# Start-up of the first FFN stage: delivery of the first pre-norm gain row and the order of the first matmul half

A Trainium2 kernel in raw Bass, reviewed for correctness before it was run.

## The reference

~~~python
import jax, jax.numpy as jnp
from jax import lax
import numpy as np
D_MODEL = 1024
BATCH = 1
SEQ = 512
DEPTH = 2
CHUNK = 64
Q_BLOCK = 128
D_FF = 2816
EPS = 1e-6
ROPE_BASE = 10000.0
ROPE_DIM = 32
MLA_HEADS = 8
MLA_Q_RANK = 256
MLA_KV_RANK = 128
MLA_NOPE = 64
MLA_ROPE = ROPE_DIM
MLA_V = 64
GLA_HEADS = 4
GLA_DK = 32
GLA_DV = 64
GLA_GATE_RANK = 16
GLA_TAU = 16.0
RET_HEADS = 4
RET_DK = ROPE_DIM
RET_DV = 64
MLA_WIDTH = MLA_HEADS * MLA_V
GLA_WIDTH = GLA_HEADS * GLA_DV
RET_WIDTH = RET_HEADS * RET_DV
MIX_WIDTH = MLA_WIDTH + GLA_WIDTH + RET_WIDTH
IN_SPLITS = (
    MLA_Q_RANK, MLA_KV_RANK, MLA_ROPE,
    GLA_HEADS * GLA_DK, GLA_HEADS * GLA_DK, GLA_WIDTH,
    GLA_GATE_RANK, GLA_WIDTH,
    RET_HEADS * RET_DK, RET_HEADS * RET_DK, RET_WIDTH,
    RET_WIDTH,
)
D_IN = sum(IN_SPLITS)
kernel_name = "hybrid_mla_gla_retention_macaron"
def rms_norm(x, g):
    xf = x.astype(jnp.float32)
    y = xf * lax.rsqrt(jnp.mean(xf * xf, axis=-1, keepdims=True) + EPS)
    return (y * g.astype(jnp.float32)).astype(x.dtype)
def swiglu(x, w_gate, w_up, w_down):
    return (jax.nn.silu(x @ w_gate) * (x @ w_up)) @ w_down
def rope_tables(positions):
    inv = ROPE_BASE ** (-jnp.arange(0, ROPE_DIM, 2, dtype=jnp.float32) / ROPE_DIM)
    ang = positions.astype(jnp.float32)[..., None] * inv
    return jnp.cos(ang), jnp.sin(ang)
def apply_rope(x, cos, sin):
    xf = x.astype(jnp.float32)
    x1, x2 = jnp.split(xf, 2, axis=-1)
    c, s = cos[:, :, None, :], sin[:, :, None, :]
    return jnp.concatenate([x1 * c - x2 * s, x1 * s + x2 * c], axis=-1).astype(x.dtype)
def block_causal_attention(q, k, v):
    B, S, H, Dq = q.shape
    Dv = v.shape[-1]
    nb = S // Q_BLOCK
    scale = Dq ** -0.5
    qb = jnp.moveaxis(q.reshape(B, nb, Q_BLOCK, H, Dq), 1, 0)
    q_chunk = (jnp.arange(S) // CHUNK).reshape(nb, Q_BLOCK)
    k_chunk = jnp.arange(S) // CHUNK
    def one_block(args):
        q_blk, qc = args
        s = jnp.einsum('bqhd,bkhd->bhqk', q_blk, k,
                       preferred_element_type=jnp.float32) * scale
        mask = k_chunk[None, :] <= qc[:, None]
        s = jnp.where(mask, s, jnp.finfo(jnp.float32).min)
        p = jax.nn.softmax(s, axis=-1).astype(v.dtype)
        return jnp.einsum('bhqk,bkhe->bqhe', p, v)
    out = lax.map(one_block, (qb, q_chunk))
    return jnp.moveaxis(out, 0, 1).reshape(B, S, H, Dv)
def chunk_state_scan(d_state, decay):
    def step(s, inp):
        ds, dec = inp
        return dec * s + ds, s
    s0 = jnp.zeros_like(d_state[:, 0])
    _, s_before = lax.scan(step, s0, (jnp.moveaxis(d_state, 1, 0), jnp.moveaxis(decay, 1, 0)))
    return jnp.moveaxis(s_before, 0, 1)
def gla_chunked(q, k, v, log_a):
    B, S, H, DK = q.shape
    DV = v.shape[-1]
    N, L = S // CHUNK, CHUNK
    r = lambda t: t.reshape(B, N, L, H, t.shape[-1]).astype(jnp.float32)
    q, k, v, g = r(q), r(k), r(v), r(log_a)
    b = jnp.cumsum(g, axis=2)
    b_last = b[:, :, -1]
    eb, enb = jnp.exp(b), jnp.exp(-b)
    q_fwd, k_fwd = q * eb, k * enb
    a_low = jnp.einsum('bnihd,bnjhd->bnhij', q_fwd, k_fwd)
    a_up = jnp.einsum('bnihd,bnjhd->bnhij', q * enb, k * eb)
    lower = jnp.tril(jnp.ones((L, L), dtype=bool))
    attn = jnp.where(lower, a_low, a_up)
    o_intra = jnp.einsum('bnhij,bnjhe->bnihe', attn, v)
    k_state = k * jnp.exp(b_last[:, :, None] - b)
    d_state = jnp.einsum('bnjhd,bnjhe->bnhde', k_state, v)
    s_before = chunk_state_scan(d_state, jnp.exp(b_last)[..., None])
    o_inter = jnp.einsum('bnihd,bnhde->bnihe', q_fwd, s_before)
    return (o_intra + o_inter).reshape(B, S, H, DV)
def retention_chunked(q, k, v):
    B, S, H, DK = q.shape
    DV = v.shape[-1]
    N, L = S // CHUNK, CHUNK
    r = lambda t: t.reshape(B, N, L, H, t.shape[-1]).astype(jnp.float32)
    q, k, v = r(q), r(k), r(v)
    log_gamma = jnp.log1p(-jnp.exp2(-5.0 - jnp.arange(H, dtype=jnp.float32)))
    idx = jnp.arange(L, dtype=jnp.float32)
    dist = jnp.abs(idx[:, None] - idx[None, :])
    decay_mat = jnp.exp(log_gamma[:, None, None] * dist)
    scores = jnp.einsum('bnihd,bnjhd->bnhij', q, k) * decay_mat
    o_intra = jnp.einsum('bnhij,bnjhe->bnihe', scores, v)
    q_dec = jnp.exp(log_gamma[None, :] * (idx[:, None] + 1.0))
    k_dec = jnp.exp(log_gamma[None, :] * (L - 1.0 - idx[:, None]))
    d_state = jnp.einsum('bnjhd,bnjhe,jh->bnhde', k, v, k_dec)
    chunk_dec = jnp.broadcast_to(jnp.exp(log_gamma * L)[None, None, :, None, None], (1, N, H, 1, 1))
    s_before = chunk_state_scan(d_state, chunk_dec)
    o_inter = jnp.einsum('bnihd,bnhde,ih->bnihe', q, s_before, q_dec)
    return (o_intra + o_inter).reshape(B, S, H, DV)
def hybrid_mixer(h, cos, sin, w_in, mla_q_norm_g, mla_w_q_up, mla_kv_norm_g, mla_w_kv_up,
                 gla_w_gate_up, gla_b_gate, gla_norm_g, ret_norm_g, w_out):
    B, S, _ = h.shape
    offsets = np.cumsum(IN_SPLITS)[:-1].tolist()
    (mq, mkv, mkr, gq, gk, gv, gg, gr, rq, rk, rv, rg) = jnp.split(h @ w_in, offsets, axis=-1)
    qh = (rms_norm(mq, mla_q_norm_g) @ mla_w_q_up).reshape(B, S, MLA_HEADS, MLA_NOPE + MLA_ROPE)
    q_pe = apply_rope(qh[..., MLA_NOPE:], cos, sin)
    kvh = (rms_norm(mkv, mla_kv_norm_g) @ mla_w_kv_up).reshape(B, S, MLA_HEADS, MLA_NOPE + MLA_V)
    k_pe = apply_rope(mkr[:, :, None, :], cos, sin)
    q_mla = jnp.concatenate([qh[..., :MLA_NOPE], q_pe], axis=-1)
    k_mla = jnp.concatenate([kvh[..., :MLA_NOPE],
                             jnp.broadcast_to(k_pe, (B, S, MLA_HEADS, MLA_ROPE))], axis=-1)
    o_mla = block_causal_attention(q_mla, k_mla, kvh[..., MLA_NOPE:]).reshape(B, S, MLA_WIDTH)
    g_q = gq.reshape(B, S, GLA_HEADS, GLA_DK) * (GLA_DK ** -0.5)
    g_k = gk.reshape(B, S, GLA_HEADS, GLA_DK)
    g_v = gv.reshape(B, S, GLA_HEADS, GLA_DV)
    log_a = jax.nn.log_sigmoid((gg @ gla_w_gate_up + gla_b_gate).astype(jnp.float32)) / GLA_TAU
    o_g = gla_chunked(g_q, g_k, g_v, log_a.reshape(B, S, GLA_HEADS, GLA_DK)).astype(h.dtype)
    o_gla = (rms_norm(o_g, gla_norm_g) * jax.nn.silu(gr.reshape(B, S, GLA_HEADS, GLA_DV))
             ).reshape(B, S, GLA_WIDTH)
    r_q = apply_rope(rq.reshape(B, S, RET_HEADS, RET_DK), cos, sin)
    r_k = apply_rope(rk.reshape(B, S, RET_HEADS, RET_DK), cos, sin) * (RET_DK ** -0.5)
    o_r = retention_chunked(r_q, r_k, rv.reshape(B, S, RET_HEADS, RET_DV)).astype(h.dtype)
    o_ret = (rms_norm(o_r, ret_norm_g) * jax.nn.silu(rg.reshape(B, S, RET_HEADS, RET_DV))
             ).reshape(B, S, RET_WIDTH)
    return jnp.concatenate([o_mla, o_gla, o_ret], axis=-1) @ w_out
def setup_inputs(seed: int = 0) -> dict:
    key = jax.random.key(seed)
    ks = jax.random.split(key, 24)
    f32 = jnp.float32
    nrm = lambda k, shape, fan_in: jax.random.normal(k, shape, f32) * (fan_in ** -0.5)
    gain = lambda k, n: 1.0 + 0.02 * jax.random.normal(k, (DEPTH, n), f32)
    x = jax.random.normal(ks[0], (BATCH, SEQ, D_MODEL), f32)
    offset = jax.random.randint(ks[1], (BATCH, 1), 0, SEQ, dtype=jnp.int32)
    positions = offset + jnp.arange(SEQ, dtype=jnp.int32)[None, :]
    return {
        "x": x,
        "positions": positions,
        "ffn1_pre_g": gain(ks[2], D_MODEL),
        "ffn1_post_g": gain(ks[3], D_MODEL),
        "ffn1_w_gate": nrm(ks[4], (DEPTH, D_MODEL, D_FF), D_MODEL),
        "ffn1_w_up": nrm(ks[5], (DEPTH, D_MODEL, D_FF), D_MODEL),
        "ffn1_w_down": nrm(ks[6], (DEPTH, D_FF, D_MODEL), D_FF),
        "mix_pre_g": gain(ks[7], D_MODEL),
        "mix_post_g": gain(ks[8], D_MODEL),
        "w_in": nrm(ks[9], (DEPTH, D_MODEL, D_IN), D_MODEL),
        "mla_q_norm_g": gain(ks[10], MLA_Q_RANK),
        "mla_w_q_up": nrm(ks[11], (DEPTH, MLA_Q_RANK, MLA_HEADS * (MLA_NOPE + MLA_ROPE)), MLA_Q_RANK),
        "mla_kv_norm_g": gain(ks[12], MLA_KV_RANK),
        "mla_w_kv_up": nrm(ks[13], (DEPTH, MLA_KV_RANK, MLA_HEADS * (MLA_NOPE + MLA_V)), MLA_KV_RANK),
        "gla_w_gate_up": nrm(ks[14], (DEPTH, GLA_GATE_RANK, GLA_HEADS * GLA_DK), GLA_GATE_RANK),
        "gla_b_gate": 0.1 * jax.random.normal(ks[15], (DEPTH, GLA_HEADS * GLA_DK), f32),
        "gla_norm_g": gain(ks[16], GLA_DV),
        "ret_norm_g": gain(ks[17], RET_DV),
        "w_out": nrm(ks[18], (DEPTH, MIX_WIDTH, D_MODEL), MIX_WIDTH),
        "ffn2_pre_g": gain(ks[19], D_MODEL),
        "ffn2_post_g": gain(ks[20], D_MODEL),
        "ffn2_w_gate": nrm(ks[21], (DEPTH, D_MODEL, D_FF), D_MODEL),
        "ffn2_w_up": nrm(ks[22], (DEPTH, D_MODEL, D_FF), D_MODEL),
        "ffn2_w_down": nrm(ks[23], (DEPTH, D_FF, D_MODEL), D_FF),
    }
def reference(x, positions, ffn1_pre_g, ffn1_post_g, ffn1_w_gate, ffn1_w_up, ffn1_w_down,
              mix_pre_g, mix_post_g, w_in, mla_q_norm_g, mla_w_q_up, mla_kv_norm_g, mla_w_kv_up,
              gla_w_gate_up, gla_b_gate, gla_norm_g, ret_norm_g, w_out,
              ffn2_pre_g, ffn2_post_g, ffn2_w_gate, ffn2_w_up, ffn2_w_down):
    cos, sin = rope_tables(positions)
    for l in range(DEPTH):
        f = swiglu(rms_norm(x, ffn1_pre_g[l]), ffn1_w_gate[l], ffn1_w_up[l], ffn1_w_down[l])
        x = x + 0.5 * rms_norm(f, ffn1_post_g[l])
        m = hybrid_mixer(rms_norm(x, mix_pre_g[l]), cos, sin, w_in[l],
                         mla_q_norm_g[l], mla_w_q_up[l], mla_kv_norm_g[l], mla_w_kv_up[l],
                         gla_w_gate_up[l], gla_b_gate[l], gla_norm_g[l], ret_norm_g[l], w_out[l])
        x = x + rms_norm(m, mix_post_g[l])
        f = swiglu(rms_norm(x, ffn2_pre_g[l]), ffn2_w_gate[l], ffn2_w_up[l], ffn2_w_down[l])
        x = x + 0.5 * rms_norm(f, ffn2_post_g[l])
    return x
_drawn_inputs = setup_inputs
def setup_inputs(seed=0):
    import zlib
    import numpy as np
    out = dict(_drawn_inputs(seed))
    spreads = {}
    factors = {'mla_q_norm_g': 8.0,
     'mla_kv_norm_g': 7.035,
     'gla_norm_g': 14.664,
     'ret_norm_g': 15.744,
     'ffn2_pre_g': 3.818,
     'ffn2_post_g': 5.538}
    for name, (base, spread) in spreads.items():
        noise = np.random.default_rng([zlib.crc32(name.encode()), seed]).standard_normal(out[name].shape)
        drawn = base * np.exp(spread * noise) if base else spread * noise
        out[name] = __import__('jax').numpy.asarray(drawn.astype(out[name].dtype))
    for name, factor in factors.items():
        out[name] = (out[name] * factor).astype(out[name].dtype)
    return out
~~~

## The kernel before

This version passed the check below.

Parts that the change does not touch are left out, as marked.

~~~python
from contextlib import ExitStack
import concourse.bass as bass
from concourse import mybir
ALU = mybir.AluOpType
ACT = mybir.ActivationFunctionType
F32 = mybir.dt.float32
F32R = mybir.dt.float32r
I32 = mybir.dt.int32
AX_X = mybir.AxisListType.X
P = 128
SEQ = 512
D = 1024
DT = D // P
DEPTH = 2
FF = 2816
FT = FF // P
CHUNK = 64
NCHUNK = SEQ // CHUNK
BLK = SEQ // P
EPS = 1e-6
TAU = 16.0
HEADS = 8
NOPE, ROPE, DV = 64, 32, 64
QK = NOPE + ROPE
QR, KVR = 256, 128
GH, DK = 4, 32
GV = GH * DV
GATE_RANK = 16
MASKED = -3.0e38
FFN_PAIRS = FT + FT // 2
IN_PAIRS, OUT_PAIRS = 8, 4
MIX_PAIRS = IN_PAIRS + OUT_PAIRS
PAIRS = 2 * FFN_PAIRS + MIX_PAIRS
SLAB = 8 * P
STAGES = 3 * DEPTH
NORMS = 2
SHARES = (0.5, 1.0, 0.5)
G_Q, G_KV, G_GLA, G_RET = 0, 2, 3, 4
GAINS = 5
C_ID = 0
C_TRI = C_ID + P
C_ROT = C_TRI + P
C_DEC = C_ROT + P
C_LOW = C_DEC + GH * P
C_QDEC = C_LOW + CHUNK
C_KDEC = C_QDEC + CHUNK
C_CDEC = C_KDEC + CHUNK
C_SIGN = C_CDEC + 1
C_TWICE = C_SIGN + 1
C_HSEL = C_TWICE + 64
C_INV = C_HSEL + 2
CONSTS = C_INV + 1
FFN_START = [4, 5, 6, 7, 0, 1, 2, 3]
ROUND_F = 6
FAST = range(3, FT)
HALF = SEQ // 2
KH = DT // 2
BLOCK = KH * P
SLOT_RING = (2, 1, 0)
SPLITS = FT // 2
MIX_START, MIX_REST = [0, 1, 6], [2, 3, 4, 5, 7]
TWO_PI = 6.283185307179586
# ... lines 63 to 65 left out
ROUND = 12582912.0
QK_BANK, LIN_BANKS, OUT_BANK = 0, (1, 6), 7
RING = (2, 3, 4, 5)
STEPS = HEADS * BLK
AHEAD = 3
LIN_STEP = 3
NORM_STEP = LIN_STEP + 3 * BLK
GATE_STEP = NORM_STEP + 5
# ... lines 74 to 88 left out
def hybrid_trunk(nc, x_in, positions, stream, gains_in, norm_gains, w_q_up, w_kv_up, w_gate_up, b_gate, consts, out):
    ctx = ExitStack()
    with ctx:
        def sb(name, shape, dt=F32, stack=ctx):
            return stack.enter_context(nc.sbuf_tensor(name, shape, dt))
        per_layer, ahead = {}, {}
        def sem(name, times, before=0):
            made = ctx.enter_context(nc.semaphore(name))
# ... lines 97 to 102 left out
        ps = ctx.enter_context(nc.psum_tensor("ps", [P, 8, 512], F32))
# ... lines 104 to 113 left out
        WH = sb("WH", [P, 2, 2 * SLAB], F32R)
        WL = sb("WL", [P, 2, 2 * SLAB], F32R)
# ... lines 116 to 145 left out
        with ExitStack() as hidden:
            h = sb("h", [P, FT, SEQ], F32, hidden)
            TH = sb("TH", [P, 4, KH, HALF], F32R, hidden)
            TL = sb("TL", [P, 4, KH, HALF], F32R, hidden)
# ... lines 150 to 165 left out
        with ExitStack() as summing:
            sb("t_head", [P, 2, SEQ], F32, summing)
            T = sb("T", [P, 4, KH, HALF], F32, summing)
# ... lines 169 to 202 left out
        low = const[:, C_LOW:C_LOW + CHUNK].bitcast(I32)
        q_dec = const[:, C_QDEC:C_QDEC + CHUNK]
        k_dec = const[:, C_KDEC:C_KDEC + CHUNK]
        chunk_dec = const[:, C_CDEC:C_CDEC + 1]
        sign = const[:, C_SIGN:C_SIGN + 1]
        twice = const[:, C_TWICE:C_TWICE + 2 * ROPE]
        head_sel = const[:, C_HSEL:C_HSEL + 2]
        inv_freq = const[:, C_INV:C_INV + 1]
        pair_out = (kt_gla, kt_ret)
        further = {3: W3, 4: W4, 5: W5}
        def wH(slot):
            return WH[:, slot, :] if slot < 2 else WH2[:] if slot == 2 else further[slot][:, 0, :]
        def wL(slot):
            return WL[:, slot, :] if slot < 2 else WL2[:] if slot == 2 else further[slot][:, 1, :]
        def held_h(t, n):
            return t[:].rearrange("p t k i -> p (t k i)")[:, n % 4 * 2 * SEQ:(n % 4 + 1) * 2 * SEQ]
        def block_of(t, b):
            return t[:, :, b * P:(b + 1) * P]
        def turned_block(b):
            return ps[:, 2 * b:2 * b + 2, :].rearrange("p a (j i) -> p (a j) i", i=P)
        landed = [sem(f"pair_landed{i}", 0) for i in range(2)]
        wH_ready = sem("wH_ready", 0)
        wL_ready = sem("wL_ready", 0)
        pair_done = sem("pair_done", 0)
        gains_landed = sem("gains_landed", 0)
        ident_landed = sem("ident_landed", 0)
        x_landed = [sem(f"x_landed{i}", 0) for i in range(BLK)]
        norm_g_landed = sem("norm_g_landed", 0)
        start_ready = sem("start_ready", 0)
        f_ready = sem("f_ready", 0)
        sum_f_ready = sem("sum_f_ready", 0)
        mean_f_ready = sem("mean_f_ready", 0)
        rstd_f_ready = sem("rstd_f_ready", 0)
        x_ready = sem("x_ready", 0)
        sum_x_ready = sem("sum_x_ready", 0)
        mean_x_ready = sem("mean_x_ready", 0)
        rstd_x_ready = sem("rstd_x_ready", 0)
        xn_ready = sem("xn_ready", 0)
        x_turned = sem("x_turned", 0)
        xH_ready = sem("xH_ready", 0)
        xL_ready = sem("xL_ready", 0)
        col_ready = sem("col_ready", NORMS)
        mean_ready = sem("mean_ready", NORMS)
        rstd_ready = sem("rstd_ready", NORMS)
        spread_ready = sem("spread_ready", NORMS)
        o_spread = sem("o_spread", 3)
        silu_ready = sem("silu_ready", 0)
        h_ready = sem("h_ready", 0)
        x_late_ready = sem("x_late_ready", 0)
        t3_made = sem("t3_made", 0)
        t1_part = sem("t1_part", 0)
        t1_made = sem("t1_made", 0)
        t2_made = sem("t2_made", 0)
        t4_part = sem("t4_part", 0)
        t4_made = sem("t4_made", 0)
# ... lines 258 to 320 left out
        gatedL_ready = sem("gatedL_ready", 4)
        headsH_ready = sem("headsH_ready", HEADS // 2)
        headsL_ready = sem("headsL_ready", HEADS // 2)
        vm_psum = sem("vm_psum", BLK)
        vm_kept = sem("vm_kept", BLK)
        q_psum = sem("q_psum", HEADS)
        q_kept = sem("q_kept", HEADS)
        q_ready = sem("q_ready", HEADS)
        k_psum = sem("k_psum", HEADS)
        k_kept = sem("k_kept", HEADS)
        kpe_psum = sem("kpe_psum", 1)
        kpe_copied = sem("kpe_copied", 2)
        scored = sem("scored", HEADS * BLK)
        top_ready = sem("top_ready", HEADS * BLK)
        exped = sem("exped", HEADS * BLK)
        turned = sem("turned", HEADS * BLK)
        turn_kept = sem("turn_kept", HEADS * BLK)
        valued = sem("valued", HEADS * BLK)
        head_kept = sem("head_kept", HEADS)
        heads_turned = sem("heads_turned", HEADS // 2)
        block = ctx.enter_context(nc.Block())
        @block.sync
        def _(sp):
            def load_pair(p):
                sp.dma_start(raw[:, p % 2, :], stream[p]).then_inc(landed[p % 2], 16)
            def load_norm_gains(k):
                for j, row in enumerate((2 * k, 2 * k + 1)):
                    if 0 < row < 2 * STAGES + 1:
                        sp.dma_start(norm_g[:, j, :], norm_gains[row].partition_broadcast(P)).then_inc(norm_g_landed, 16)
            sp.dma_start(x[:, 0, :], x_in[:, 0, :]).then_inc(x_landed[0], 16)
            load_norm_gains(0)
            sp.dma_start(ident[:], consts[:, C_ID:C_ID + P]).then_inc(ident_landed, 16)
            sp.dma_start(x[:, 1, :], x_in[:, 1, :]).then_inc(x_landed[1], 16)
            load_pair(0)
            for b in range(2, BLK):
                sp.dma_start(x[:, b, :], x_in[:, b, :]).then_inc(x_landed[b], 16)
            load_pair(1)
            sp.dma_start(gains_all[:], gains_in.rearrange("l p g -> p l g")).then_inc(gains_landed, 16)
            for stage in range(STAGES):
                base, pairs = first_pair_of(stage), MIX_PAIRS if stage % 3 == 1 else FFN_PAIRS
                for p in range(base, base + pairs):
                    if p < 2:
                        continue
                    sp.wait_ge(wH_ready, p - 1)
                    sp.wait_ge(wL_ready, p - 1)
                    if p == base + FT + 6:
                        sp.wait_ge(pair_done, base + FT + 2)
                        load_norm_gains(stage + 1)
                    load_pair(p)
                if stage % 3 == 1:
                    sp.wait_ge(q_psum, HEADS * (stage // 3 + 1))
                    sp.wait_ge(k_psum, HEADS * (stage // 3 + 1))
                    load_norm_gains(stage + 1)
            for b in range(BLK):
                sp.wait_ge(x_ready, BLK * (STAGES - 1) + b + 1)
                sp.dma_start(out[:, b, :], x[:, b, :]).then_inc(out_stored, 16)
            sp.wait_ge(out_stored, 16 * BLK)
        @block.tensor
        def _(pe):
            mm = nc.tensor.matmul
            pe.wait_ge(start_ready, 1)
            pe.wait_ge(ident_landed, 16)
            def three(dst, wh, wl, xh, xl, start, stop):
                mm(dst, wh, xh, start=start, stop=False)
                mm(dst, wh, xl, start=False, stop=False)
                return mm(dst, wl, xh, start=False, stop=stop)
            def wait_pair(p):
                pe.wait_ge(wH_ready, p + 1)
                pe.wait_ge(wL_ready, p + 1)
            def turn_block(stage, b):
                pe.wait_ge(xn_ready, BLK * stage + b + 1)
                for t in range(DT):
                    last = nc.tensor.transpose(ps[:, 2 * b + t // 4, t % 4 * P:(t % 4 + 1) * P],
                                               xn[:, b % 2, t * P:(t + 1) * P], ident[:])
                last.then_inc(x_turned, 1)
            def half_pair(slot, banks, half, widths, middle):
                tok = slice(half * SEQ // 2, (half + 1) * SEQ // 2)
                for k in range(DT):
                    if k in middle:
                        turn_block(*middle[k])
                    for j in range(2):
                        at = j * SLAB + k * P
                        last = three(ps[0:widths[j], banks[j], tok], wH(slot)[:, at:at + widths[j]],
                                     wL(slot)[:, at:at + widths[j]], xH[:, k, tok], xL[:, k, tok],
                                     k == 0, k == DT - 1)
                return last
            def enter(stage, base, widths=(P, P)):
                if stage == 0:
                    turn_block(0, 0)
                    turn_block(0, 1)
                wait_pair(base)
                pe.wait_ge(xH_ready, BLK * stage + 2)
                pe.wait_ge(xL_ready, BLK * stage + 2)
                lower = half_pair(2, (0, 1), 0, (P, P), {})
                if stage:
                    lower.then_inc(pair_done, 1)
                wait_pair(base + 1)
                half_pair(slot_of(stage, 1), (2, 3), 0, widths, {1: (stage, 2), 3: (stage, 3)})
                pe.wait_ge(xH_ready, BLK * stage + 4)
                pe.wait_ge(xL_ready, BLK * stage + 4)
                half_pair(2, (0, 1), 1, (P, P), {}).then_inc(pair_done, 1)
                half_pair(slot_of(stage, 1), (2, 3), 1, widths, {}).then_inc(pair_done, 1)
            for layer in range(DEPTH):
                due = counter(layer)
                def tiles_pair(p, slot, banks, middle=None):
                    wait_pair(p)
                    for k in range(DT):
                        if k == DT // 2 and middle is not None:
                            middle()
                        for j in range(2):
                            at = j * SLAB + k * P
                            last = three(ps[:, banks[j], :], wH(slot)[:, at:at + P], wL(slot)[:, at:at + P],
                                         xH[:, k, :], xL[:, k, :], k == 0, k == DT - 1)
                    last.then_inc(pair_done, 1)
                def down_tile(slot, d, held, first, last_pair):
                    b, half = divmod(d, 2)
                    tok = slice(b * P, (b + 1) * P)
                    for j in range(2):
                        cols = slice(j * SLAB + half * SEQ, j * SLAB + (half + 1) * SEQ)
                        h, l = held[j]
                        last = three(ps[:, d, :], h[:, tok], l[:, tok], wH(slot)[:, cols], wL(slot)[:, cols],
                                     first and j == 0, last_pair and j == 1)
                    return last
                def down_pair(p, slot, held, first, order=range(2 * BLK), emptied=None):
                    wait_pair(p)
                    for d in order:
                        if emptied is not None and d in (4, 0):
                            pe.wait_ge(h_ready, emptied - {2: 2, 4: 1, 0: 0}[d])
                        last = down_tile(slot, d, held, first, False)
                    last.then_inc(pair_done, 1)
                def last_pairs(stage, p, slots, held):
                    for b in range(BLK):
                        for n in range(3):
                            if b == 0:
                                wait_pair(p + n)
                            if b >= 2 and n == 1 and stage < STAGES - 1:
                                turn_block(stage + 1, b - 2)
                            for d in (2 * b, 2 * b + 1):
                                last = down_tile(slots[n], d, held[n], False, n == 2)
                                if n == 2:
                                    last.then_inc(f_ready, 1)
                                elif d == 2 * BLK - 1:
                                    last.then_inc(pair_done, 1)
                def product(dst, slot, j, xh, xl):
                    for k in range(KH):
                        at = j * BLOCK + k * P
                        last = three(dst, wH(slot)[:, at:at + P], wL(slot)[:, at:at + P], xh[:, k, :], xl[:, k, :],
                                     k == 0, k == KH - 1)
                    return last
                def seven(p, h_free, n, j, t_count):
                    b0 = j % 2 * 4
                    sums_at, rest_at = sums_slot(j), rest_slot(j)
                    early, late = slice(0, HALF), slice(HALF, SEQ)
                    pe.wait_ge(h_ready, h_free)
                    pe.wait_ge(sumsH_ready, n + 1)
                    pe.wait_ge(sumsL_ready, n + 1)
                    product(ps[:, b0, early], sums_at, 3, xH[:, 0:KH, early], xL[:, 0:KH, early]).then_inc(p1_done, 1)
                    pe.wait_ge(tL_ready, t_count + 3)
                    product(ps[:, b0 + 1, early], sums_at, 2, TH[:, 1], TL[:, 1]).then_inc(p6_done, 1)
# ... lines 480 to 485 left out
                    pe.wait_ge(u2_ready, n + 1)
                    product(ps[:, b0 + 1, late], rest_at, 0, xH[:, KH:DT, late], xL[:, KH:DT, late]).then_inc(p3_done, 1)
                    pe.wait_ge(u3_ready, n + 1)
                    product(ps[:, b0 + 2, late], rest_at, 1, xH[:, KH:DT, early], xL[:, KH:DT, early]).then_inc(pair_done, 1)
                def ffn(stage, f_stage, base):
                    n0, s0 = FT * f_stage, len(FAST) * f_stage
# ... lines 492 to 507 left out
                def mixer(stage, base):
# ... lines 509 to 554 left out
                    last.then_inc(spread_ready, 1)
                    mm(ps[:, 5, :], rot, rq[:], start=True, stop=True).then_inc(rot_ready, 1)
                    def rotate_rk():
                        pe.wait_ge(exp_ready, due(exp_ready, 3))
                        mm(ps[:, 7, :], rot, rk[:], start=True, stop=True).then_inc(rot_ready, 1)
                    pair(7, (2, 3), middle=rotate_rk)
                    pe.wait_ge(in_kept, due(in_kept, 10))
                    mm(ps[0:QK, 1, :], rot[NOPE:QK, 0:QK], krgg[NOPE:QK, :], start=True, stop=True).then_inc(rot_ready, 1)
                    pe.wait_ge(k_ready, due(k_ready, 3))
                    pe.wait_ge(latent_ready, due(latent_ready, 3))
# ... lines 565 to 571 left out
                    def make_values(b):
                        mm(ps[:, RING[b], :], ckv[:, b * P:(b + 1) * P],
                           wkv[:].rearrange("p (h c) -> p h c", h=HEADS)[:, :, NOPE:NOPE + DV],
                           start=True, stop=True).then_inc(vm_psum, 1)
                    def make_q(h):
                        if h >= 1:
# ... lines 578 to 584 left out
                    def make_k(h):
                        pe.wait_ge(q_kept, due(q_kept, h + 1))
                        pe.wait_ge(q_ready, due(q_ready, h + 1))
                        at = h * (NOPE + DV)
                        mm(ps[0:NOPE, QK_BANK, :], wkv[:, at:at + NOPE], ckv[:], start=True, stop=True).then_inc(k_psum, 1)
                    def state_parts(b):
                        if b:
# ... lines 592 to 637 left out
                    def linear_squares(t):
                        pe.wait_ge(o_sq, due(o_sq, t + 1))
                        for c in range(BLK):
                            last = mm(ps[:, LIN_BANKS[0], t * 8 + 2 * c:t * 8 + 2 * c + 2], sq[:, t % 2, c * P:(c + 1) * P],
                                      head_sel, start=True, stop=True)
                        last.then_inc(o_sq_used if t < 3 else col_ready, 1)
                    def linear_spread(t):
                        if t == 0:
# ... lines 646 to 648 left out
                        for c in range(BLK):
                            for h in range(2):
                                at = t * 8 + 2 * c + h
                                last = mm(ps[h * DV:(h + 1) * DV, LIN_BANKS[t % 2], c * P:(c + 1) * P],
                                          rstd[:, at:at + 1].broadcast_to([P, DV]), ident[:], start=True, stop=True)
                        last.then_inc(o_spread if t < 3 else spread_ready, 1)
                    def linear(n):
                        if n < LIN_STEP:
# ... lines 657 to 665 left out
                    def scores(m):
# ... lines 667 to 672 left out
                        mm(ps[:, RING[m % 4], 0:(b + 1) * P], qT[:, h % 2, b * P:(b + 1) * P],
                           kT[:, h % 2, 0:(b + 1) * P], start=True, stop=True).then_inc(scored, 1)
                    def turn(m):
                        pe.wait_ge(exped, due(exped, m + 1))
# ... lines 677 to 691 left out
                    def turn_heads(i, bank):
                        pe.wait_ge(head_kept, due(head_kept, 2 * i + 2))
                        if bank == QK_BANK:
                            pe.wait_ge(k_kept, due(k_kept, min(2 * i + 5, HEADS)))
                        for b in range(BLK):
                            last = nc.tensor.transpose(ps[:, bank, b * P:(b + 1) * P], pair_out[i % 2][:, b, :], ident[:])
# ... lines 698 to 705 left out
                    mm(ps[NOPE:P, LIN_BANKS[0], :], twice[NOPE:QK, :], krgg[NOPE:QK, :], start=True,
                       stop=True).then_inc(kpe_psum, 1)
                    make_k(0)
                    pe.wait_ge(kt_kept, due(kt_kept, 2))
# ... lines 710 to 750 left out
        def _(act):
            af = nc.scalar.activation
            steps = [0]
            for layer in range(DEPTH):
# ... lines 755 to 759 left out
                def high(p, m, raw_slot, slot, done):
                    act.wait_ge(landed[raw_slot], 16 * (m + 1))
                    act.wait_ge(pair_done, done)
                    af(wH(slot), raw[:, raw_slot, :], ACT.Copy).then_inc(wH_ready, 1)
                def high_at(base, i):
                    high(base + i, (base + i) // 2, (base + i) % 2, i % 2, base + i - 1)
                def high_next(stage, base, i):
# ... lines 767 to 771 left out
                    elif stage:
                        act.wait_ge(f_ready, 2 * BLK * (stage - 1) + (1 if i == 1 else 2 * BLK))
                    af(wH(slot_of(stage, i)), raw[:, (base + i) % 2, :], ACT.Copy).then_inc(wH_ready, 1)
                def square_f(stage, b):
                    for d in (2 * b, 2 * b + 1):
# ... lines 777 to 791 left out
                def high_x(stage, b):
                    act.wait_ge(x_turned, BLK * stage + b + 1)
                    af(block_of(xH, b), turned_block(b), ACT.Copy).then_inc(xH_ready, 1)
                def enter(stage, base):
                    if stage == 0:
# ... lines 797 to 807 left out
                    else:
# ... lines 809 to 822 left out
                        high_x(stage, 3)
                def hidden(n, p, banks, first=False):
                    act.wait_ge(pair_done, p + 1)
                    if not first:
# ... lines 827 to 831 left out
                def high_sums(n, j, raw_slot, free, count):
# ... lines 833 to 835 left out
                    af(wH(slot)[:, 0:3 * BLOCK], sums[:, 0:3].rearrange("p s i -> p (s i)"), ACT.Copy)
                    af(wH(slot)[:, 3 * BLOCK:4 * BLOCK], raw[:, raw_slot, 0:BLOCK], ACT.Copy).then_inc(sumsH_ready, 1)
                def high_rest(n, j, raw_slot, free, count):
                    act.wait_ge(free, count)
                    act.wait_ge(s4_made, n + 1)
                    slot = rest_slot(j)
                    af(wH(slot)[:, 0:BLOCK], sums[:, 3], ACT.Copy)
                    af(wH(slot)[:, BLOCK:3 * BLOCK], raw[:, raw_slot, BLOCK:3 * BLOCK], ACT.Copy).then_inc(wH_ready, 1)
                def split_high(f_stage, base, n):
                    act.wait_ge(h_ready, FT * f_stage + 2 * n + 2)
# ... lines 846 to 850 left out
                def ffn(stage, f_stage, base):
                    n0, s0 = FT * f_stage, len(FAST) * f_stage
                    enter(stage, base)
                    for b in (2, 3):
                        act.wait_ge(xL_ready, BLK * stage + b + 1)
                        af(x_late[:, :, (b - 2) * P:(b - 1) * P], turned_block(b), ACT.Copy).then_inc(x_late_ready, 1)
                    high_t(2, t3_made, f_stage + 1)
# ... lines 858 to 864 left out
                    hidden(n0 + 2, base + 2, (4, 5))
                    def fast(i, j, more=True):
                        f, n = ROUND_F * i + 3 + j, s0 + ROUND_F * i + j
                        act.wait_ge(p1_done, n + 1)
# ... lines 869 to 894 left out
                def mixer(stage, base):
# ... lines 896 to 969 left out
                    def keep_heads(i, bank):
                        act.wait_ge(heads_turned, due(heads_turned, i + 1))
                        af(xH[:, i, :], ps[:, bank, :], ACT.Copy).then_inc(headsH_ready, 1)
                    def linear(n):
                        if LIN_STEP <= n < NORM_STEP:
# ... lines 975 to 995 left out
                        elif GATE_STEP + 2 <= n < GATE_STEP + 6:
                            t = n - GATE_STEP - 2
                            act.wait_ge(o_gated, due(o_gated, t + 1))
                            af(xH[:, 4 + t, :], heads[:, t, :], ACT.Copy).then_inc(gatedH_ready, 1)
                    for n, b in enumerate((2, 3, 0, 1)):
                        if b == 0:
# ... lines 1002 to 1014 left out
                    for n in range(STEPS):
                        h, b = divmod(n, BLK)
                        keep_turn(n)
                        if h and h % 2 == 0 and b == 3:
                            keep_heads(h // 2 - 1, QK_BANK)
                        if h + 2 < HEADS and b == 1:
                            keep_q(h + 2)
                        if h + 2 < HEADS and b == 2:
                            keep_k(h + 2)
                        linear(n)
# ... lines 1025 to 1034 left out
            for b in range(BLK):
                square_f(STAGES, b)
        @block.vector
        def _(dve):
            tt, ts, stt = nc.vector.tensor_tensor, nc.vector.tensor_scalar, nc.vector.scalar_tensor_tensor
            steps = [0]
            nc.vector.memset(ones[:], 1.0)
            nc.vector.memset(ones_row[:], 1.0)
            nc.vector.memset(minus_half[:], -0.5).then_inc(start_ready, 1)
            for layer in range(DEPTH):
                due = counter(layer)
                def link(instruction):
                    steps[0] += 1
                    instruction.then_inc(dve_step, 1)
                    dve.wait_ge(dve_step, due(dve_step, steps[0]))
                def lows(p, raw_slot, slot):
                    dve.wait_ge(wH_ready, p + 1)
                    tt(wL(slot), raw[:, raw_slot, :], wH(slot).bitcast(F32), ALU.subtract).then_inc(wL_ready, 1)
                def low_at(stage, base, i):
                    lows(base + i, (base + i) % 2, slot_of(stage, i))
                def low_half(base, i, j):
                    if j == 0:
                        dve.wait_ge(wH_ready, base + i + 1)
                    half = slice(j * SLAB, (j + 1) * SLAB)
                    last = tt(WL[:, i % 2, half], raw[:, (base + i) % 2, half], WH[:, i % 2, half].bitcast(F32),
                              ALU.subtract)
                    if j:
                        last.then_inc(wL_ready, 1)
                def average_f(stage, b):
                    share = SHARES[(stage - 1) % 3]
                    dve.wait_ge(sum_f_ready, 2 * BLK * (stage - 1) + 2 * b + 2)
                    stt(mean_f[:, b:b + 1], sum_f[:, 2 * b:2 * b + 1], EPS / (share * share), sum_f[:, 2 * b + 1:2 * b + 2],
                        ALU.add, ALU.add).then_inc(mean_f_ready, 1)
                def residual(stage, b):
                    if b == 0:
                        dve.wait_ge(norm_g_landed, 16 * min(2 * stage + 1, 2 * STAGES))
                    dve.wait_ge(rstd_f_ready, BLK * (stage - 1) + b + 1)
                    dve.wait_ge(x_ready, BLK * (stage - 1) + b)
                    link(stt(step[:].rearrange("p (a i) -> p a i", a=2), ps[:, 2 * b:2 * b + 2, :], rstd_f[:, b:b + 1],
                             norm_g[:, 0, :].rearrange("p (a i) -> p a i", a=2), ALU.mult, ALU.mult))
                    tt(x[:, b, :], x[:, b, :], step[:], ALU.add).then_inc(x_ready, 1)
                def average_x(stage, b):
                    dve.wait_ge(sum_x_ready, BLK * stage + b + 1)
                    ts(mean_x[:, b:b + 1], sum_x[:, b:b + 1], EPS, None, ALU.add).then_inc(mean_x_ready, 1)
                def normed(stage, b):
                    if stage == 0 and b == 0:
                        dve.wait_ge(norm_g_landed, 16)
                    dve.wait_ge(rstd_x_ready, BLK * stage + b + 1)
                    if b >= 2:
                        dve.wait_ge(x_turned, BLK * stage + b - 1)
                    stt(xn[:, b % 2, :], x[:, b, :], rstd_x[:, b:b + 1], norm_g[:, 1, :], ALU.mult,
                        ALU.mult).then_inc(xn_ready, 1)
                def low_x(stage, b):
                    dve.wait_ge(xH_ready, BLK * stage + b + 1)
                    tt(block_of(xL, b), turned_block(b), block_of(xH, b).bitcast(F32), ALU.subtract).then_inc(xL_ready, 1)
                def enter(stage, base):
                    if stage == 0:
                        average_x(0, 0)
                        average_x(0, 1)
                        normed(0, 0)
                        normed(0, 1)
                        low_at(stage, base, 0)
                        low_x(0, 0)
                        low_x(0, 1)
                        average_x(0, 2)
                        average_x(0, 3)
                        low_at(stage, base, 1)
                        normed(0, 2)
                        normed(0, 3)
                    else:
                        low_at(stage, base, 0)
                        average_f(stage, 0)
                        residual(stage, 0)
                        low_at(stage, base, 1)
                        average_x(stage, 0)
                        normed(stage, 0)
                        average_f(stage, 1)
                        residual(stage, 1)
                        average_x(stage, 1)
                        normed(stage, 1)
                        low_x(stage, 0)
                        average_f(stage, 2)
                        residual(stage, 2)
                        average_x(stage, 2)
                        low_x(stage, 1)
                        normed(stage, 2)
                        average_f(stage, 3)
                        residual(stage, 3)
                        average_x(stage, 3)
                        normed(stage, 3)
                    low_x(stage, 2)
                    low_x(stage, 3)
                    low_at(stage, base, 2)
                def hidden(n, f, banks):
                    dve.wait_ge(silu_ready, n + 1)
                    tt(h[:, f, :], gate_sum[:], ps[:, banks[1], :], ALU.mult).then_inc(h_ready, 1)
                def make_t31(f_stage):
                    dve.wait_ge(x_late_ready, 2 * f_stage + 2)
                    tt(T[:, 2], x_late[:, KH:DT, :], x_late[:, 0:KH, :], ALU.subtract).then_inc(t3_made, 1)
                    tt(T[:, 0], x_late[:, 0:KH, :], xH[:, 0:KH, 0:HALF].bitcast(F32),
                       ALU.subtract).then_inc(t1_part, 1)
                    dve.wait_ge(t1_part, f_stage + 1)
                    tt(T[:, 0], T[:, 0], xL[:, 0:KH, 0:HALF].bitcast(F32),
                       ALU.subtract).then_inc(t1_made, 1)
                def low_t(f_stage, t, nth, used=None):
# ... lines 1140 to 1143 left out
                def low_sums(n, j, raw_slot):
                    slot = sums_slot(j)
                    dve.wait_ge(sumsH_ready, n + 1)
                    tt(wL(slot)[:, 0:3 * BLOCK], sums[:, 0:3].rearrange("p s i -> p (s i)"),
                       wH(slot)[:, 0:3 * BLOCK].bitcast(F32), ALU.subtract)
                    tt(wL(slot)[:, 3 * BLOCK:4 * BLOCK], raw[:, raw_slot, 0:BLOCK],
                       wH(slot)[:, 3 * BLOCK:4 * BLOCK].bitcast(F32), ALU.subtract).then_inc(sumsL_ready, 1)
                def low_rest(p, j, raw_slot):
                    slot = rest_slot(j)
                    dve.wait_ge(wH_ready, p + 1)
                    tt(wL(slot)[:, 0:BLOCK], sums[:, 3], wH(slot)[:, 0:BLOCK].bitcast(F32), ALU.subtract)
                    tt(wL(slot)[:, BLOCK:3 * BLOCK], raw[:, raw_slot, BLOCK:3 * BLOCK],
                       wH(slot)[:, BLOCK:3 * BLOCK].bitcast(F32), ALU.subtract).then_inc(wL_ready, 1)
                def split_low(f_stage, n):
                    dve.wait_ge(hH_ready, SPLITS * f_stage + n + 1)
                    tt(held_h(TL, n), h[:, 2 * n:2 * n + 2, :].rearrange("p f i -> p (f i)"),
                       held_h(TH, n).bitcast(F32), ALU.subtract).then_inc(hL_ready, 1)
                def ffn(stage, f_stage, base):
# ... lines 1162 to 1173 left out
                    hidden(n0 + 2, 2, (4, 5))
                    def fast(i, j, more=True):
                        f, n = ROUND_F * i + 3 + j, s0 + ROUND_F * i + j
                        b0 = j % 2 * 4
# ... lines 1178 to 1222 left out
                def mixer(stage, base):
# ... lines 1224 to 1240 left out
                    for c in (C1, C2, C3):
                        link(stt(sin[:], cos[:], -c, sin[:], ALU.mult, ALU.add))
                    ts(sin[:], sin[:], 3.1415925, -3.1415925, ALU.min, ALU.max).then_inc(angle_ready, 1)
                    dve.wait_ge(pair_done, base + 3)
                    ts(gq, ps[:, 4, :], DK ** -0.5, None, ALU.mult).then_inc(in_kept, 1)
# ... lines 1246 to 1258 left out
                    dve.wait_ge(soft_ready, due(soft_ready, 1))
                    stt(zg[:], ps[:, 7, :], 0.0, kf[:], ALU.min, ALU.subtract).then_inc(log_ready, 1)
                    low_at(stage, base, 6)
                    dve.wait_ge(cum_ready, due(cum_ready, 1))
# ... lines 1263 to 1265 left out
                    for j in range(2):
                        stt(mq[:, j, :], mq[:, j, :], gains_all[:, layer, G_Q + j:G_Q + j + 1], ps[:, 6, :], ALU.mult,
                            ALU.mult).then_inc(latent_ready, 1)
                    stt(ckv[:], ckv[:], gains_all[:, layer, G_KV:G_KV + 1], ps[:, 4, :], ALU.mult, ALU.mult).then_inc(latent_ready, 1)
                    dve.wait_ge(exp_ready, due(exp_ready, 3))
                    tt(kf[:], gk[:], enb[:], ALU.mult).then_inc(k_ready, 1)
# ... lines 1272 to 1416 left out
        def _(pool):
# ... lines 1418 to 1433 left out
            for layer in range(DEPTH):
# ... lines 1435 to 1440 left out
                def ffn(stage, f_stage, base):
                    s0 = len(FAST) * f_stage
                    def make_sums(i, j, first=False):
                        n = s0 + ROUND_F * i + j
                        r = raw[:, (base + 3 + j) % 2]
# ... lines 1446 to 1455 left out
                        if not first:
                            pool.wait_ge(wL_ready, base + 3 + ROUND_F * i + j)
                        sub(sums[:, 3], a12, sums[:, 2], ALU.subtract).then_inc(s4_made, 1)
                    enter(stage)
# ... lines 1460 to 1598 left out
def kernel(**inputs):
# ... lines 1600 to 1604 left out
    args = {k: nc.dram_tensor(k, v.shape, mybir.dt.from_np(v.dtype), kind="ExternalInput").ap()
            for k, v in arrays.items()}
    out = nc.dram_tensor("out", (P, BLK, D), F32, kind="ExternalOutput").ap()
# ... lines 1608 to 1612 left out
~~~

## The change

The change shortens the time before the tensor engine does useful work in stage 0. The first pre-norm gain row is loaded once into partition 0 and spread to all partitions by a ones-row matmul into PSUM banks 6 and 7, in place of a DMA that broadcasts it to 128 partitions. The first half-pair of stage 0 is split into three passes (high weights by high x, low weights by high x, high weights by low x), so each pass waits only for the operands it needs. The vector engine also normalises blocks 2 and 3 before it splits the second weight pair.

~~~diff
--- before.py
+++ after.py
@@ -226,8 +226,10 @@
         pair_done = sem("pair_done", 0)
         gains_landed = sem("gains_landed", 0)
         ident_landed = sem("ident_landed", 0)
         x_landed = [sem(f"x_landed{i}", 0) for i in range(BLK)]
+        row_landed = sem("row_landed", 0)
+        row_spread = sem("row_spread", 0)
         norm_g_landed = sem("norm_g_landed", 0)
         start_ready = sem("start_ready", 0)
         f_ready = sem("f_ready", 0)
         sum_f_ready = sem("sum_f_ready", 0)
@@ -344,12 +346,12 @@
             def load_pair(p):
                 sp.dma_start(raw[:, p % 2, :], stream[p]).then_inc(landed[p % 2], 16)
             def load_norm_gains(k):
                 for j, row in enumerate((2 * k, 2 * k + 1)):
-                    if 0 < row < 2 * STAGES + 1:
+                    if 1 < row < 2 * STAGES + 1:
                         sp.dma_start(norm_g[:, j, :], norm_gains[row].partition_broadcast(P)).then_inc(norm_g_landed, 16)
             sp.dma_start(x[:, 0, :], x_in[:, 0, :]).then_inc(x_landed[0], 16)
-            load_norm_gains(0)
+            sp.dma_start(norm_g[0:1, 1, :], norm_gains[1:2]).then_inc(row_landed, 16)
             sp.dma_start(ident[:], consts[:, C_ID:C_ID + P]).then_inc(ident_landed, 16)
             sp.dma_start(x[:, 1, :], x_in[:, 1, :]).then_inc(x_landed[1], 16)
             load_pair(0)
             for b in range(2, BLK):
@@ -378,8 +380,12 @@
         @block.tensor
         def _(pe):
             mm = nc.tensor.matmul
             pe.wait_ge(start_ready, 1)
+            pe.wait_ge(row_landed, 16)
+            for a in range(2):
+                last = mm(ps[:, 6 + a, :], ones_row[0:1, :], norm_g[0:1, 1, a * SEQ:(a + 1) * SEQ], start=True, stop=True)
+            last.then_inc(row_spread, 1)
             pe.wait_ge(ident_landed, 16)
             def three(dst, wh, wl, xh, xl, start, stop):
                 mm(dst, wh, xh, start=start, stop=False)
                 mm(dst, wh, xl, start=False, stop=False)
@@ -403,17 +409,32 @@
                         last = three(ps[0:widths[j], banks[j], tok], wH(slot)[:, at:at + widths[j]],
                                      wL(slot)[:, at:at + widths[j]], xH[:, k, tok], xL[:, k, tok],
                                      k == 0, k == DT - 1)
                 return last
+            def first_half(base):
+                tok = slice(0, SEQ // 2)
+                def part(w, xs, start, stop):
+                    for k in range(DT):
+                        for j in range(2):
+                            at = j * SLAB + k * P
+                            mm(ps[:, j, tok], w[:, at:at + P], xs[:, k, tok], start=start and k == 0, stop=stop and k == DT - 1)
+                pe.wait_ge(wH_ready, base + 1)
+                pe.wait_ge(xH_ready, 2)
+                part(wH(2), xH, True, False)
+                pe.wait_ge(wL_ready, base + 1)
+                part(wL(2), xH, False, False)
+                pe.wait_ge(xL_ready, 2)
+                part(wH(2), xL, False, True)
             def enter(stage, base, widths=(P, P)):
                 if stage == 0:
                     turn_block(0, 0)
                     turn_block(0, 1)
-                wait_pair(base)
-                pe.wait_ge(xH_ready, BLK * stage + 2)
-                pe.wait_ge(xL_ready, BLK * stage + 2)
-                lower = half_pair(2, (0, 1), 0, (P, P), {})
-                if stage:
+                    first_half(base)
+                else:
+                    wait_pair(base)
+                    pe.wait_ge(xH_ready, BLK * stage + 2)
+                    pe.wait_ge(xL_ready, BLK * stage + 2)
+                    lower = half_pair(2, (0, 1), 0, (P, P), {})
                     lower.then_inc(pair_done, 1)
                 wait_pair(base + 1)
                 half_pair(slot_of(stage, 1), (2, 3), 0, widths, {1: (stage, 2), 3: (stage, 3)})
                 pe.wait_ge(xH_ready, BLK * stage + 4)
@@ -1066,9 +1087,9 @@
                     stt(mean_f[:, b:b + 1], sum_f[:, 2 * b:2 * b + 1], EPS / (share * share), sum_f[:, 2 * b + 1:2 * b + 2],
                         ALU.add, ALU.add).then_inc(mean_f_ready, 1)
                 def residual(stage, b):
                     if b == 0:
-                        dve.wait_ge(norm_g_landed, 16 * min(2 * stage + 1, 2 * STAGES))
+                        dve.wait_ge(norm_g_landed, 16 * min(2 * stage, 2 * STAGES - 1))
                     dve.wait_ge(rstd_f_ready, BLK * (stage - 1) + b + 1)
                     dve.wait_ge(x_ready, BLK * (stage - 1) + b)
                     link(stt(step[:].rearrange("p (a i) -> p a i", a=2), ps[:, 2 * b:2 * b + 2, :], rstd_f[:, b:b + 1],
                              norm_g[:, 0, :].rearrange("p (a i) -> p a i", a=2), ALU.mult, ALU.mult))
@@ -1077,14 +1098,18 @@
                     dve.wait_ge(sum_x_ready, BLK * stage + b + 1)
                     ts(mean_x[:, b:b + 1], sum_x[:, b:b + 1], EPS, None, ALU.add).then_inc(mean_x_ready, 1)
                 def normed(stage, b):
                     if stage == 0 and b == 0:
-                        dve.wait_ge(norm_g_landed, 16)
+                        dve.wait_ge(row_spread, 1)
                     dve.wait_ge(rstd_x_ready, BLK * stage + b + 1)
                     if b >= 2:
                         dve.wait_ge(x_turned, BLK * stage + b - 1)
-                    stt(xn[:, b % 2, :], x[:, b, :], rstd_x[:, b:b + 1], norm_g[:, 1, :], ALU.mult,
-                        ALU.mult).then_inc(xn_ready, 1)
+                    if stage == 0:
+                        stt(xn[:, b % 2, :].rearrange("p (a i) -> p a i", a=2), x[:, b, :].rearrange("p (a i) -> p a i", a=2),
+                            rstd_x[:, b:b + 1], ps[:, 6:8, :], ALU.mult, ALU.mult).then_inc(xn_ready, 1)
+                    else:
+                        stt(xn[:, b % 2, :], x[:, b, :], rstd_x[:, b:b + 1], norm_g[:, 1, :], ALU.mult,
+                            ALU.mult).then_inc(xn_ready, 1)
                 def low_x(stage, b):
                     dve.wait_ge(xH_ready, BLK * stage + b + 1)
                     tt(block_of(xL, b), turned_block(b), block_of(xH, b).bitcast(F32), ALU.subtract).then_inc(xL_ready, 1)
                 def enter(stage, base):
@@ -1097,11 +1122,11 @@
                         low_x(0, 0)
                         low_x(0, 1)
                         average_x(0, 2)
                         average_x(0, 3)
-                        low_at(stage, base, 1)
                         normed(0, 2)
                         normed(0, 3)
+                        low_at(stage, base, 1)
                     else:
                         low_at(stage, base, 0)
                         average_f(stage, 0)
                         residual(stage, 0)
~~~

## The check

The check is the build for the chip, then a run in the instruction-level simulator with its race detector on. The run must end, and the outputs must be finite and agree with the reference within bounds. The ways it can end:

A. it passes
B. a data race: two accesses to the same memory (SBUF, PSUM or DRAM) that nothing orders, a PSUM bank conflict among them
C. a semaphore race: a wait that different increments can meet, or an increment or clear that is not ordered with a wait and can change what the wait sees
D. deadlock or hang: instructions wait on each other for ever, whether the build finds the cycle, the simulator stops, or the run times out
E. NaN or inf turns up in an output or on the way
F. wrong values: finite, but they differ from the reference by more than the check allows
G. a read of memory that was never written or still holds another tile's data, or an access out of bounds
H. the build refuses the kernel: no space, an operand or instruction that the hardware rules do not allow, or a check of the builder such as low-precision accumulation
I. the chip stops the program with an error

## The review, before the run

**Banks 0 and 1 at the start of stage 0 (least trusted).** `turn_block(0, 0)` transposes x block 0 into `ps[:, 2 * b + t // 4, ...]`, which for b = 0 is banks 0 and 1. Two engines then read that block. ACT does so in `high_x(0, 0)`. DVE does so in `low_x(0, 0)`: `tt(block_of(xL, b), turned_block(b), ...)`, where `turned_block(0)` is `ps[:, 0:2, :]`.

The old `enter` waited for `xH_ready >= 2` and `xL_ready >= 2` before any matmul of the half-pair. The `xL_ready` wait therefore guarded two things: the `xL` operand, and the release of banks 0 and 1 by their last reader.

The new `first_half` waits only for `wH_ready >= 1` and `xH_ready >= 2`. It then runs `part(wH(2), xH, True, False)`, which writes `ps[:, j, tok]` for j = 0, 1 and columns 0..255. The `xL_ready` wait comes two passes later.

Does anything else order `low_x(0, 0)` before that write?
- `wH_ready` and `xH_ready` are ACT increments. `low_x(0, 0)` itself waits for `xH_ready >= 1`, so it runs after ACT's first copy and in parallel with the second.
- On DVE, `low_at(stage, base, 0)` comes before `low_x(0, 0)`, so even `wL_ready >= 1` does not cover the read. That wait also follows the first pass.
- In the shown code, `high_x` waits only for `x_turned`, which PE increments. Nothing from `low_x` returns to ACT before `xH_ready` reaches 2.

So the PE write of banks 0 and 1 and the DVE read of the same bytes are unordered. The PSUM page of the Trainium skill also makes simultaneous access by two engines to one bank and quadrant a collision. If PE wins, `xL` of block 0 becomes a partial product minus `xH`. That value error comes after the race.

**Banks 2 and 3.** `low_x(0, 1)` reads them. The next half-pair writes them only after `first_half` has waited for `xL_ready >= 2`. Safe.

**Banks 6 and 7.** PE writes the spread gains and increments `row_spread`; DVE waits for it in `normed(0, 0)`. The next writer is `turn_block(0, 3)`, which waits for `xn_ready >= 4`, after all four reads. Safe.

**`norm_g` row.** SP loads `norm_g[0:1, 1, :]` and PE waits for `row_landed` 16. `load_norm_gains(1)` overwrites it only after a `pair_done` wait, which PE reaches after the spread. Safe.

**`norm_g_landed` counts.** The DMAs are now 2 for each k = 1..5 and 1 for k = 6, which makes 11. The wait `16 * min(2 * stage, 2 * STAGES - 1)` gives 32 at stage 1, 160 at stage 5 and 176 at stage 6. Correct.

**Order on DVE.** `normed(0, 2)` and `normed(0, 3)` need `x_turned` 1 and 2. PE supplies both before it needs pair 1. Moving `low_at(stage, base, 1)` later makes no cycle.

**Shapes.** Each spread matmul is K = 1, N = 512 fp32, one bank. `normed` views `xn` and `x` as `[P, 2, 512]` against `ps[:, 6:8, :]`, with one PSUM tensor input. The declaration of `ones_row` is not shown, so a shape or dtype refusal keeps a small chance. Its memset comes before the `start_ready` increment.

**Accumulation.** Each bank gets one start at k = 0 of the first pass and one stop at k = 7 of the third. The two groups lie in different banks. The sum has the same terms in another order, which is harmless. `pair_done` was not incremented here in stage 0 before, and still is not.

**Semaphores.** The two new ones each have one producer and one target value.

A 2%, B 90%, C 1%, D 1%, E 1%, F 2%, G 1%, H 2%, I 0%.

Forecast: B.

## The result

The version failed with a data race.

~~~text
PsumBankConflict: PSUM bank conflict (core 0): PE WRITE(ps) and the earlier DVE READ(ps) both use PSUM bank 0, partitions 0-31, and nothing orders them: the earlier instruction is DVE instruction #9 and engine PE is only synchronized with DVE instructions through #7. Two engines may not access one 2048-byte PSUM bank within the same 32-partition quadrant at the same time, reads included and whether or not their bytes overlap (here partitions 0-127 on DVE and 0-127 on PE): the bank is one single-ported RAM per partition and the hardware does not arbitrate. On trn2 the NEFF runs to completion and NRT reports TRAINIUM_NC_ERROR_TYPE_PSUM_COLLISION (NRT_EXEC_COMPLETED_WITH_ERR, code 1004), a colliding read can return corrupted data and a colliding Activation or DVE write is mostly dropped; measured for every pairing of a PE write, an Activation read or write and a DVE read or write in one block, clean across quadrants and across banks. Order the two with a semaphore wait, or put them on different banks. (neuron-cc's scheduler fences such pairs, in a pass concourse does not run; Tile serializes the accesses to each PSUM bank.)
Prior Instruction I-11869 : DVE TensorTensor wait:S[xH_ready]>=1 out=[dt.float32r@xL_set:[[4096, 128], [512, 8], [1, 128]]] in=[dt.float32@ps_set:[[4096, 128], [1, 1024]], dt.float32@xH_set:[[4096, 128], [512, 8], [1, 128]]] op=AluOpType.subtract  update:S[xL_ready]++1
Current Instruction I-578 :  PE Matmult wait:S[xH_ready]>=2 out=[dt.float32@ps_set:[[4096, 128], [1, 256]]] in=[dt.float32r@xH_set:[[4096, 128], [1, 256]], dt.float32r@WH2_set:[[2048, 128], [1, 128]]] start_tensor_calc=True stop_tensor_calc=False tile_size=(128, 128) tile_position=(0, 0) 
~~~

## The repair

A later version passed the same check. Against the failing version:

~~~diff
--- before.py
+++ after.py
@@ -413,23 +413,23 @@
             def first_half(base):
                 tok = slice(0, SEQ // 2)
                 def part(w, xs, start, stop):
                     for k in range(DT):
                         for j in range(2):
                             at = j * SLAB + k * P
                             mm(ps[:, j, tok], w[:, at:at + P], xs[:, k, tok], start=start and k == 0, stop=stop and k == DT - 1)
                 pe.wait_ge(wH_ready, base + 1)
                 pe.wait_ge(xH_ready, 2)
+                pe.wait_ge(xL_ready, 2)
                 part(wH(2), xH, True, False)
+                part(wH(2), xL, False, False)
                 pe.wait_ge(wL_ready, base + 1)
-                part(wL(2), xH, False, False)
-                pe.wait_ge(xL_ready, 2)
-                part(wH(2), xL, False, True)
+                part(wL(2), xH, False, True)
             def enter(stage, base, widths=(P, P)):
                 if stage == 0:
                     turn_block(0, 0)
                     turn_block(0, 1)
                     first_half(base)
                 else:
                     wait_pair(base)
                     pe.wait_ge(xH_ready, BLK * stage + 2)
                     pe.wait_ge(xL_ready, BLK * stage + 2)
@@ -1112,21 +1112,21 @@
                 def low_x(stage, b):
                     dve.wait_ge(xH_ready, BLK * stage + b + 1)
                     tt(block_of(xL, b), turned_block(b), block_of(xH, b).bitcast(F32), ALU.subtract).then_inc(xL_ready, 1)
                 def enter(stage, base):
                     if stage == 0:
                         average_x(0, 0)
                         average_x(0, 1)
                         normed(0, 0)
                         normed(0, 1)
-                        low_at(stage, base, 0)
                         low_x(0, 0)
                         low_x(0, 1)
+                        low_at(stage, base, 0)
                         average_x(0, 2)
                         average_x(0, 3)
                         normed(0, 2)
                         normed(0, 3)
                         low_at(stage, base, 1)
                     else:
                         low_at(stage, base, 0)
                         average_f(stage, 0)
                         residual(stage, 0)
~~~

## Which parts matter

Each of these was run through the same check:

- only the part of the repair at lines 422 to 426 (from `part(wH(2), xH, True, False)`) of the failing version: passed the check
- only the part of the repair at lines 1121 to 1124 (from `low_at(stage, base, 0)`) of the failing version: failed with a data race, as before

## Why

**The fault.** `turn_block(0, 0)` transposes x block 0 into `ps[:, 2 * b + t // 4, ...]`, which for b = 0 is banks 0 and 1. ACT reads them in `high_x(0, 0)`, and DVE reads them later in `low_x(0, 0)`, through `tt(block_of(xL, b), turned_block(b), ...)`. The first half-pair of stage 0 writes its products into the same two banks.

The old `enter` waited for `xL_ready` before that half-pair. The wait protected the operand `xL`, and it also told PE that DVE had finished with banks 0 and 1. `first_half` moves it to just before the third pass, where `xL` is an operand. Inside `first_half` the first pass, `part(wH(2), xH, True, False)`, has only two waits in front of it: `pe.wait_ge(wH_ready, base + 1)` and `pe.wait_ge(xH_ready, 2)`. Both count ACT increments. ACT waits for nothing from `low_x` on the way to them in the lines shown, and the tool finds no such order either.

**The message, counted out.** DVE's instructions in code order are:
- #1 to #3: the three memsets.
- #4 and #5: `average_x(0, 0)` and `average_x(0, 1)`.
- #6 and #7: `normed(0, 0)` and `normed(0, 1)`.
- #8: `low_at(stage, base, 0)`.
- #9: `low_x(0, 0)`.

PE is synchronized through #7 because `turn_block(0, 1)` waits for `xn_ready` 2. Instruction #9 reads 1024 columns of `ps`, which are banks 0 and 1, and increments `xL_ready`. The PE matmul carries `start_tensor_calc=True`, waits for `xH_ready` 2 and writes 256 columns of bank 0. The bytes overlap as well as the bank.

**The repair.** The line that removes the fault is `pe.wait_ge(xL_ready, 2)`, placed before the first `part`. At stage 0 the count of 2 means that `low_x(0, 0)` and `low_x(0, 1)` have completed, so the read of banks 0 and 1 comes before the write. This is a real order, not a silenced check. The run of the PE part alone passed.

The DVE part alone, which moves `low_at(stage, base, 0)` behind the two `low_x` calls, failed as before. It makes the read earlier, but PE's first write still waits on nothing from it. With the wait in place it has another use: `xL_ready` reaches 2 without waiting for the low split of the first weight pair, and the repaired `first_half` needs `wL` only in its last pass.

The PE part also swaps the second and third passes and moves the stop flag with them. By the code this has no bearing on the race. The moved wait with the old pass order was not run.

**Not settled.** No run shows whether the values would have come out wrong, or which engine would have reached the banks first on a chip. The ACT lines that order `high_x` against the weight copy at stage 0 are left out. No timing is shown, so the cost of the earlier wait is unknown.

## On a chip

Yes, it could do harm: the PSUM page of the Trainium skill says that two engines in one bank and quadrant at the same time raise an error, that the run completes with status 1004, and that colliding reads mostly return wrong data. The code adds a second harm without any collision in time: if the PE write lands first, `low_x(0, 0)` subtracts from partial products instead of the turned x in the overwritten columns. Whether either happens in a given run depends on timing that nothing here shows.

## The review in hindsight

The forecast was right, for the right reason and at the right place. The deciding step was to treat the old `xL_ready` wait as guarding two things, "the `xL` operand, and the release of banks 0 and 1 by their last reader", and then to look for any other edge from `low_x(0, 0)` to the first matmul.

It tested each remaining wait by its producer. It ruled out `wH_ready` and `xH_ready` because ACT increments them and, in the shown code, waits for nothing from `low_x` before it does. It ruled out `wL_ready` because `low_at(stage, base, 0)` stands before `low_x(0, 0)` on DVE, and because that wait follows the first pass. The tool's "only synchronized with DVE instructions through #7" says the same.

One detail is too broad. The review says that `xL` of block 0 becomes a partial product minus `xH`. The matmuls write only columns 0 to 255 of banks 0 and 1, which hold x tiles 0, 1, 4 and 5 of the block. Tiles 2, 3, 6 and 7 keep their turned values, although the bank conflict covers the whole bank.

## What to carry to other kernels

When a wait is moved later so that matmuls start sooner, list everything it ordered, not only the operand it is named after: it may also be the sole sign that a PSUM bank has been read out. For the first write into a reused bank, name every engine that reads the old contents and find a wait that covers each one's last read, directly or through another engine. Reordering the reader on its own engine did not replace that wait here, as the run of the DVE part alone shows. Check by bank and 32-partition quadrant, since the PSUM page of the Trainium skill counts disjoint columns of one bank as a collision too.
